# A change to a kernel

A Trainium2 kernel in Tile. Each change is traced through the code before it is run; then its result is given, and at the end why.

## The inputs

From the reference program:

~~~python
D_MODEL = 1024
BATCH = 1
SEQ = 1024
DEPTH = 1
GRID_W = 64
CTX_LEN = 256
HEAD_DIM = 64
ROPE_THETA = 10000.0
NORM_EPS = 1e-6
F32 = jnp.float32
A_HEADS = 4
A_QK = HEAD_DIM
A_V = 2 * HEAD_DIM
A_QBLOCK = 128
B_HEADS = 4
B_DK = HEAD_DIM // 2
B_DV = HEAD_DIM
B_GATE_RANK = 16
B_GATE_TAU = 16.0
B_CHUNK = 64
C_HEADS = 4
C_DH = HEAD_DIM
NA_ROWS = 8
NA_COLS = 16
A_WIDTH = A_HEADS * A_V
B_WIDTH = B_HEADS * B_DV
C_WIDTH = C_HEADS * C_DH
MIX_WIDTH = A_WIDTH + B_WIDTH + C_WIDTH
IN_SIZES = (A_HEADS * 2 * A_QK, A_HEADS * 2 * A_QK, A_WIDTH,
            B_HEADS * B_DK, B_HEADS * B_DK, B_WIDTH, B_WIDTH, 2 * B_GATE_RANK,
            C_WIDTH, C_WIDTH, C_WIDTH)
IN_WIDTH = sum(IN_SIZES)
N_GROUPS = 4
EXPERTS_PER_GROUP = 8
N_EXPERTS = N_GROUPS * EXPERTS_PER_GROUP
TOP_K = 2
EXPERT_HIDDEN = 512
MOE_BLOCK = 128
kernel_name = 'hybrid_prefix_diffusion_trunk'
_drawn_inputs = setup_inputs
def setup_inputs(seed: int = 0) -> dict:
    key = jax.random.key(seed)
    ks = jax.random.split(key, 23)
    D = D_MODEL
    def nrm(k, shape, s):
        return jax.random.normal(k, shape, F32) * s
    return {
        'x': nrm(ks[0], (BATCH, SEQ, D), 1.0),
        'c': nrm(ks[1], (BATCH, D), 1.0),
        'ctx': nrm(ks[2], (BATCH, CTX_LEN, D), 1.0),
        'c_ctx': nrm(ks[3], (D,), 1.0),
        'w_mod': nrm(ks[4], (DEPTH, D, 6 * D), 0.5 * D ** -0.5),
        'b_mod': nrm(ks[5], (DEPTH, 6 * D), 0.02),
        'norm1_g': 1.0 + nrm(ks[6], (DEPTH, D), 0.02),
        'norm2_g': 1.0 + nrm(ks[7], (DEPTH, D), 0.02),
        'w_in': nrm(ks[8], (DEPTH, D, IN_WIDTH), D ** -0.5),
        'w_out': nrm(ks[9], (DEPTH, MIX_WIDTH, D), MIX_WIDTH ** -0.5),
        'diff_lambda': nrm(ks[10], (DEPTH, 4, A_QK), 0.1),
        'diff_sub_g': 1.0 + nrm(ks[11], (DEPTH, A_V), 0.02),
        'gla_w_decay': nrm(ks[12], (DEPTH, 2, B_GATE_RANK, B_HEADS * B_DK), B_GATE_RANK ** -0.5),
        'gla_b_decay': nrm(ks[13], (DEPTH, 2, B_HEADS * B_DK), 0.1),
        'gla_norm_g': 1.0 + nrm(ks[14], (DEPTH, B_DV), 0.02),
        'na_rel_bias': nrm(ks[15], (DEPTH, C_HEADS, 2 * NA_ROWS - 1, 2 * NA_COLS - 1), 0.02),
        'w_router_group': nrm(ks[16], (DEPTH, D, N_GROUPS), D ** -0.5),
        'b_router_group': nrm(ks[17], (DEPTH, N_GROUPS), 0.01),
        'w_router_expert': nrm(ks[18], (DEPTH, D, N_EXPERTS), D ** -0.5),
        'b_router_expert': nrm(ks[19], (DEPTH, N_EXPERTS), 0.01),
        'w_expert_up': nrm(ks[20], (DEPTH, N_EXPERTS, D, 2 * EXPERT_HIDDEN), D ** -0.5),
        'w_expert_down': nrm(ks[21], (DEPTH, N_EXPERTS, EXPERT_HIDDEN, D), EXPERT_HIDDEN ** -0.5),
        'final_g': 1.0 + nrm(ks[22], (D,), 0.02),
    }
def setup_inputs(seed=0):
    import zlib
    import numpy as np
    out = dict(_drawn_inputs(seed))
    spreads = {}
    factors = {'norm1_g': 8.0,
     'norm2_g': 4.216,
     'diff_lambda': 3.938,
     'diff_sub_g': 29.65,
     'gla_w_decay': 2.784,
     'gla_b_decay': 7.327,
     'gla_norm_g': 8.0,
     'na_rel_bias': 184.585,
     'b_router_group': 21.416,
     'b_router_expert': 21.74,
     'final_g': 24.428}
    for name, (base, spread) in spreads.items():
        noise = np.random.default_rng([zlib.crc32(name.encode()), seed]).standard_normal(out[name].shape)
        drawn = base * np.exp(spread * noise) if base else spread * noise
        out[name] = jnp.asarray(drawn.astype(out[name].dtype))
    for name, factor in factors.items():
        out[name] = (out[name] * factor).astype(out[name].dtype)
    return out
~~~

## The kernel

This version passes the check below. Parts that the changes do not touch are left out, as marked.

~~~python
import numpy as np
from contextlib import ExitStack
import concourse.bass as bass
import concourse.tile as tile
from concourse import mybir
from concourse.bass import ds
F32 = mybir.dt.float32
F32R = mybir.dt.float32r
I32 = mybir.dt.int32
U32 = mybir.dt.uint32
AF = mybir.ActivationFunctionType
OP = mybir.AluOpType
AX = mybir.AxisListType
PSUM = bass.MemoryType.PSUM
DRAM = bass.MemoryType.DRAM
D = 1024
T = 1024
L = 256
TL = T + L
NT = 8
NTL = 10
EPS = 1e-6
E = 32
H = 512
CAP = 128
SP = 3
BP1, BET, BHT, BH2, BX1, BPEV = 2, 1, 1, 2, 2, 2
IH2 = 4
QENG = "avva"
ENG = "vvpvvppvapvapvvv"
W = [75.41, 40.8, 46.34, 55.14, 99.69, 109.74, 95.03]
RE = 7
RW = 34
# ... lines 34 to 46 stand in the diff
h.2.2 a.2.0 a.1.1 h.4.0 a.2.1 h.0.2 h.4.1 S.3.0 a.3.0 h.3.2 a.3.1 C.3 S.3.1 h.5.1 h.5.0 h.4.2 w a.4.1 S.3.4 h.6.1
# ... lines 48 to 54 stand in the diff
v.31 p3.6 place.4 router.5 nb.7 p2.6 norm2.6 ma.7 q1a.7 h0.6 h1.6 q0a.7 mb.7 q0b.7 table.4 q1b.7 choose.5 router.6
a0.7 h0.7 a1.7 rank.5 h1.7 norm2.7 choose.6 place.5 router.7 table.5 rank.6 place.6 H.7 choose.7 rank.7 table.6
place.7 table.7
"""
def body(nc, tc, d, tap=None, upto=None):
    tap = tap or {}
    ctx = ExitStack()
    def out_tap(name, ap):
        if name in tap:
            nc.sync.dma_start(tap[name], ap)
    def dmab(t, src):
        nc.sync.dma_start(t, src)
    G = ctx.enter_context(tc.tile_pool(name="G", bufs=1))
    DR = ctx.enter_context(tc.tile_pool(name="DR", bufs=1, space=DRAM))
    QS = DR.tile([4, 32, 8, T], F32, name="QS")
    KS = DR.tile([4, 32, 8, TL], F32, name="KS")
    VA = DR.tile([TL, 512], F32, name="VA")
    CQ = DR.tile([2, 128, T], F32, name="CQ")
    CK = DR.tile([2, 128, TL], F32, name="CK")
    VN = DR.tile([TL, 256], F32, name="VN")
    MR = DR.tile([2, 4, 512], F32, name="MR")
    H2 = DR.tile([T, D], F32, name="H2")
# ... lines 77 to 82 stand in the diff
        ri, vi = r.bitcast(I32), v.bitcast(I32)
        yield eng.tensor_scalar(ri, vi, -0.5, 1597463007.0, op0=OP.mult, op1=OP.add)
        for _ in range(3):
            yield eng.tensor_mul(t, r, r)
            if eng is nc.vector:
                yield eng.scalar_tensor_tensor(t, t, -0.5, v, op0=OP.mult, op1=OP.mult)
                yield eng.scalar_tensor_tensor(r, t, 1.5, r, op0=OP.add, op1=OP.mult)
            else:
                yield eng.tensor_mul(t, t, v)
                yield eng.tensor_scalar(t, t, -0.5, 1.5, op0=OP.mult, op1=OP.add)
                yield eng.tensor_mul(r, r, t)
    def eng(c):
        return {"v": nc.vector, "p": nc.gpsimd}[c]
    def copy(c, o, i):
        nc.scalar.copy(o, i) if c == "a" else eng(c).tensor_copy(o, i)
    def run(g):
        for _ in g:
            pass
    def rsqrt(v, r, t, eng=nc.vector):
        run(rsqrt_steps(v, r, t, eng))
    def bcast_rows(src_row_ap, n):
        return bass.AP(tensor=src_row_ap.tensor, offset=src_row_ap.offset, ap=[[0, 128], [1, n]])
# ... lines 105 to 109 left out
    wps = [None, WP.enter_context(tc.tile_pool(name="wa", bufs=1, side="right"))]
    BQ = ExitStack()
    bq = BQ.enter_context(tc.tile_pool(name="bq", bufs=1, side="right"))
    qbT = bq.tile([128, T], F32, name="qbT")
# ... lines 114 to 118 left out
    wps[0] = HP.enter_context(tc.tile_pool(name="wb", bufs=1))
# ... lines 120 to 123 left out
    def load_w(c0, later=False):
        wp = wps[turns.pop(0)]
        wh = wp.tile([128, 8, 256], F32R, name="wh")
        wl = wp.tile([128, 8, 256], F32R, name="wl")
        def parts():
            for z in range(2):
                s = slice(4 * z, 4 * z + 4)
# ... lines 131 to 133 left out
                nc.scalar.copy(wh[:, s], raw)
# ... lines 135 to 147 left out
    ps1 = P1.enter_context(tc.tile_pool(name="ps1", bufs=2, space=PSUM))
# ... lines 149 to 155 left out
    nc.scalar.activation(ce, cc, AF.Exp, scale=-1.0)
# ... lines 157 to 190 left out
        pr = ps1.tile([128, 512], F32, name="pt")
# ... lines 192 to 196 left out
    def mod_cols(i, a=None, row=None):
        pm = ps1.tile([128, 2, 2, 2], F32, name="pm", bufs=1)
        for m in range(2):
            for j in range(2):
                cs = slice(128 * j, 128 * j + 128)
# ... lines 202 to 230 left out
    def h_make(k, ci):
        t0, n = TCH[ci]
        s = 1 if ci == 2 else 0
        pt = ps1.tile([128, 512], F32, name="pt")
# ... lines 235 to 241 left out
    def qk_add(k, ci):
        t0, n = TCH[ci]
        ks = [int(x[0]) for x in pieces if int(x[1]) == ci]
# ... lines 245 to 253 left out
    rows, sums, wst = {}, {}, {}
# ... lines 255 to 287 left out
    for (c, ci), ps in pq.items():
# ... lines 289 to 315 left out
    st, late = {}, {}
    def proj_t(wh, wl, c, t0, n):
        ps = pj.tile([128, 512], F32, name="pj")
# ... lines 319 to 328 left out
        ps = pj.tile([128, 512], F32, name="pj")
# ... lines 330 to 358 left out
    def job_tok(dst, off):
        def f(wh, wl):
            for t in range(NTL):
                ps = yield from proj_k(wh, wl, t, 256)
                ev = st["p"].tile([128, 512], F32, name="e32")[:, :256]
# ... lines 364 to 381 left out
    def job_a(isq, p):
        def f(wh, wl):
            for t0, n in TCH[:2 if isq else 3]:
# ... lines 385 to 387 left out
                if t0 < T:
                    C_, S_ = st["cos"][:, t0:t0 + n], st["sin"][:, t0:t0 + n]
                    rs = []
                    for x, y, op in ((pa, pb, OP.subtract), (pb, pa, OP.add)):
                        t1 = st["p"].tile([128, 512], F32, name="t1")
                        t2 = st["p"].tile([128, 512], F32, name="t2")
# ... lines 394 to 401 left out
                for z, r in enumerate(rs):
# ... lines 403 to 411 left out
                    dst = QS if isq else KS
# ... lines 413 to 416 left out
    ST = ExitStack()
    def stage_a():
        ST.__exit__(None, None, None)
        ST2 = ST.enter_context(ExitStack())
        rp = ST2.enter_context(tc.tile_pool(name="rp", bufs=1))
# ... lines 422 to 430 left out
        w, job, before = nxt, job_rb, None
# ... lines 432 to 454 left out
        live = set(range(len(gens)))
# ... lines 456 to 466 left out
    mm = SM.enter_context(tc.tile_pool(name="mm", bufs=1))
    PB = ExitStack()
    pb = PB.enter_context(tc.tile_pool(name="pb", bufs=1, space=PSUM))
# ... lines 470 to 507 left out
        pt = pb.tile([128, 512], F32, name="pl", bufs=2)
        nc.tensor.transpose(pt[:32, :128], bmT, ident)
        rows = mm.tile([32, 128], F32, name="rows")
# ... lines 511 to 514 left out
    def gen_s():
        S1 = ExitStack()
        bs = S1.enter_context(tc.tile_pool(name="bs", bufs=1, side="right"))
# ... lines 518 to 550 left out
        bs = S2.enter_context(tc.tile_pool(name="bt", bufs=2, side="right"))
        grow = bs.tile([128, 256], F32, name="grow", bufs=1)
        dmab(grow, bass.AP(tensor=d["gla_g"].tensor, offset=d["gla_g"].offset, ap=[[0, 128], [0, 4], [1, 64]]))
# ... lines 554 to 594 left out
                cur = bs.tile([128, 64], F32, name="s0")
# ... lines 596 to 606 left out
        for n_, (z, (c0, c1, seq)) in enumerate(flat):
# ... lines 608 to 627 left out
    def gen_l():
# ... lines 629 to 641 left out
        def prep(g, lv, hm, n_):
# ... lines 643 to 645 left out
            if hm:
# ... lines 647 to 650 left out
                ev = eqt.rearrange("p (n u i) -> p n u i", u=2, i=hm)
# ... lines 652 to 682 left out
        def products(g, lv, hm, K, Q):
# ... lines 684 to 689 left out
            if hm <= 32:
                x_ = 1 if hm == 32 else 0
                pl = pb.tile([128, 512], F32, name="pl", bufs=2)[:, :GT * 128].rearrange("p (a b) -> p a b", b=32)
                for c in range(GT):
                    for j in range(4):
                        s0, t0 = c * 128 + 32 * j, c * 128 + 32 * (j ^ x_)
# ... lines 696 to 708 left out
            else:
                pl = pb.tile([128, 512], F32, name="pl", bufs=2).rearrange("p (a b) -> p a b", b=64)
                for c in range(GT):
                    for u in range(2):
                        s0, t0 = c * 128 + 64 * u, c * 128 + 64 * (1 - u)
# ... lines 714 to 757 left out
        def readout(g):
# ... lines 759 to 771 left out
            def turn(cg, c):
                pt = pb.tile([128, 512], F32, name="pl", bufs=2)
# ... lines 774 to 776 left out
            for c in range(GT):
                cg = g * GT + c
                o3 = oB[:, c, :].rearrange("p (a b) -> p a b", b=64)
# ... lines 780 to 792 left out
        for n_, (g, lv, hm) in enumerate(levels):
# ... lines 794 to 809 left out
    def gen_c():
# ... lines 811 to 863 left out
                s = c2.tile([128, 640], F32, name="cs", bufs=3)
# ... lines 865 to 876 left out
        def trans(hp_, w, j):
            s = prob[hp_, w][j]
            pt = pc.tile([128, 640], F32, name="cps")
# ... lines 880 to 900 left out
        for n_ in range(len(pairs) + 2):
# ... lines 902 to 916 left out
    def mrow(i):
        return bass.AP(tensor=mrf.tensor, offset=mrf.offset + i * D, ap=[[0, 128], [1, D]])
# ... lines 919 to 921 left out
    def wout_part(k, hi, lo, raw):
        wout_hi(k, hi, raw)
        wout_lo(k, hi, lo, raw)
    def wout_lo(k, hi, lo, raw):
        nc.vector.tensor_sub(lo[:, k, :], raw, hi[:, k, :].bitcast(F32))
    def wout_hi(k, hi, raw):
        nc.scalar.copy(hi[:, k, :], raw)
    def wout_early(row):
        hi = wps[1].tile([128, 8, 256], F32R, name="wh").rearrange("p (k a) f -> p k (a f)", k=2)
        lo = wps[1].tile([128, 8, 256], F32R, name="wl").rearrange("p (k a) f -> p k (a f)", k=2)
        for k in range(2):
# ... lines 933 to 937 left out
            eng(ENG[13]).tensor_mul(raw, raw, m2)
            wout_part(k, hi, lo, raw)
        return hi, lo
    def wout(row):
        o3 = late["o3"]
        hi = o3.tile([128, 2, D], F32R, name="whh")
        lo = o3.tile([128, 2, D], F32R, name="whl")
        for k in range(2):
            raw = o3.tile([128, D], F32, name="raw", bufs=2)
            dmab(raw, d["w_out"][row + 128 * k:row + 128 * k + 128, :])
            eng(ENG[14]).tensor_mul(raw, raw, late["m2"])
            wout_part(k, hi, lo, raw)
        return hi, lo
    def gen_o(rows_of, hi, lo, last=False):
        o1, x1 = late["o1"], late["x1"]
        for t in range(NT):
            mix = rows_of(t)
            mh = o1.tile([128, 2, 128], F32R, name="mh", bufs=2)
            ml = o1.tile([128, 2, 128], F32R, name="ml", bufs=2)
            nc.scalar.copy(mh, mix)
            eng(ENG[15]).tensor_sub(ml, mix, mh.bitcast(F32))
            for n in range(2):
                cs = slice(512 * n, 512 * n + 512)
                ps = pj.tile([128, 512], F32, name="pj")
                for k in range(2):
                    nc.tensor.matmul(ps, lhsT=mh[:, k, :], rhs=hi[:, k, cs], start=(k == 0), stop=False)
                    nc.tensor.matmul(ps, lhsT=mh[:, k, :], rhs=lo[:, k, cs], start=False, stop=False)
                    nc.tensor.matmul(ps, lhsT=ml[:, k, :], rhs=hi[:, k, cs], start=False, stop=(k == 1))
                nc.vector.tensor_add(x1[:, t, cs], ps, x1[:, t, cs])
                if last and n:
                    nc.scalar.dma_start(X1[t * 128:(t + 1) * 128, :], x1[:, t, :])
                yield 1.3
    Xp = tc.tile_pool(name="Xp", bufs=1)
    rws, early = [], []
    Rp = ExitStack()
    A = ExitStack()
    O1 = ExitStack()
    qtl = {}
    def load_q(t, g):
        q = qtl[t, g] = late["aq"].tile([128, 2, 4, 128], F32R, name="aq")
        for z in range(2):
            src = QS[2 * z:2 * z + 2].rearrange("z i q t -> (z i) q t")[:, 4 * g:4 * g + 4, t * 128:(t + 1) * 128]
            for half in range(2):
                dmab(q[64 * half:64 * half + 64, z].bitcast(F32), src)
    def last_steps():
        ST.__exit__(None, None, None)
        HP.__exit__(None, None, None)
        late["xp"] = xp = Xp.__enter__()
        late["tabs"] = (xp.tile([128, 192], F32, name="iot"), xp.tile([128, 2, NT], F32, name="gate"),
                        xp.tile([128, NT, 9], F32, name="gmx"), xp.tile([128, 2, NT], F32, name="eid"),
# ... lines 988 to 994 stand in the diff
        late["aq"] = A.enter_context(tc.tile_pool(name="aq", bufs=2))
        late["o1"] = o1 = O1.enter_context(tc.tile_pool(name="o1", bufs=1))
        late["x1"] = x1 = O1.enter_context(tc.tile_pool(name="x1", bufs=1)).tile([128, NT, D], F32, name="x1")
        for t in range(NT):
            dmab(x1[:, t, :], d["x"][t * 128:(t + 1) * 128, :])
    def load_a():
        aps = late["aps"]
        late["kk"] = kk = [aps[i // 2].tile([128, TL], F32R, name=f"ak{i}") for i in range(8)]
        late["va"] = va = [aps[h].tile([128, NTL, 128], F32, name=f"av{h}") for h in range(4)]
        vsrc = VA.rearrange("(t p) f -> p t f", p=128)
        load_q(0, 0)
        for h in range(4):
            for i in (2 * h, 2 * h + 1):
                dmab(kk[i].bitcast(F32), KS.rearrange("z i q t -> (z i) q t")[:, i, :])
            dmab(va[h], vsrc[:, :, 128 * h:128 * h + 128])
# ... lines 1010 to 1018 left out
    mixC = McS.__enter__().tile([128, 2, T], F32, name="mixC")
    CS = ExitStack()
    c2 = CS.enter_context(tc.tile_pool(name="c2", bufs=2, side="right"))
    pc = CS.enter_context(tc.tile_pool(name="pc", bufs=2, space=PSUM))
    merge((main, W[5]), (gen_c(), W[6]))
    out_tap("mixB", mixB.rearrange("p t j q -> p j t q"))
    out_tap("mixC", mixC)
    CS.__exit__(None, None, None)
    O3 = ExitStack()
    late["o3"] = O3.enter_context(tc.tile_pool(name="o3", bufs=1, side="right"))
# ... lines 1029 to 1038 left out
    if upto == "o1":
        nc.sync.dma_start(d["out"], X1)
# ... lines 1041 to 1044 left out
    xp, kk, va = late["xp"], late["kk"], late["va"]
    iot, gate, gmx, eid, rk, sidx, gidx, sido, gido, bexp, novt, lg, run_, acc, g01 = late["tabs"]
    dmab(iot, d["iota"])
    cio, cio99, cgrp = iot[:, 0:128], iot[:, 128:160], iot[:, 160:192]
    V = nc.vector
    a2 = A.enter_context(tc.tile_pool(name="a2", bufs=2))
# ... lines 1051 to 1053 left out
    rws.extend(Rp.enter_context(tc.tile_pool(name=f"rw{i}", bufs=1, side="right")) for i in range(RE))
# ... lines 1055 to 1062 left out
    dmab(lamv, bass.AP(tensor=dl.tensor, offset=dl.offset, ap=[[0, 128], [64, 4], [1, 64]]))
# ... lines 1064 to 1114 left out
    def ring():
        rws.append(rws.pop(0))
        return rws[-1].tile([128, D], F32, name="wraw")
# ... lines 1118 to 1136 left out
        nc.scalar.activation(p_, u.s[m], AF.Exp, bias=u.nm[:, m:m + 1], accum_out=accu)
    def a_mix(u):
        nm, (p0, p1) = u.nm, u.p
# ... lines 1140 to 1142 left out
    def a_trans(u, c0, nn):
        if c0 == 0:
            u.eT = a2.tile([128, TL], F32, name="eT", bufs=BET)
        pt = apt()
# ... lines 1147 to 1162 left out
    class Til:
# ... lines 1164 to 1167 left out
        def small(self, name, shape, bufs=2):
            return w2.tile([128] + shape, F32, name=name, bufs=bufs)
        def norm(self, a=0, b=4):
            ss = self.ss[:, :, a:b]
            v = self.small("nv", [4])[:, :b - a]
            r = self.small("nr", [2, 4])[:, :, :b - a]
            W = self.eng
            if W is V:
                yield V.scalar_tensor_tensor(v, ss[:, 1], EPS, ss[:, 1], op0=OP.mult, op1=OP.mult)
                yield V.scalar_tensor_tensor(v, ss[:, 0], 1.0 / 128, v, op0=OP.mult, op1=OP.add)
            else:
                yield W.tensor_mul(v, ss[:, 1], ss[:, 1])
                yield W.tensor_scalar(v, v, EPS, None, op0=OP.mult)
                yield W.tensor_scalar(r[:, 1], ss[:, 0], 1.0 / 128, None, op0=OP.mult)
                yield W.tensor_add(v, v, r[:, 1])
            yield from rsqrt_steps(v, r[:, 0], r[:, 1], W)
            for h in range(a, b):
                yield W.tensor_scalar(self.oA[:, h, :], self.oA[:, h, :], r[:, 0, h - a:h - a + 1], None, op0=OP.mult)
        def mixt(self, a=0, b=4):
# ... lines 1187 to 1189 left out
            pt = apt()
# ... lines 1191 to 1196 left out
            cs = slice(128 * a, 128 * b)
            nc.scalar.activation(self.m[:, cs], pt[:, cs], AF.Copy, scale=gsub)
            nc.scalar.copy(self.mh[:, cs], self.m[:, cs])
        def low(self, a=0, b=4, eng=nc.gpsimd):
            cs = slice(128 * a, 128 * b)
            eng.tensor_sub(self.ml[:, cs], self.m[:, cs], self.mh[:, cs].bitcast(F32))
        def proj_heads(self, ps, n, k0, k1):
            cs = slice(512 * n, 512 * n + 512)
# ... lines 1205 to 1209 left out
        def add_x1(self, ps, n):
# ... lines 1211 to 1213 left out
            cs = slice(512 * n, 512 * n + 512)
# ... lines 1215 to 1217 left out
        def proj(self, n, ps=None):
            ps = apt()[:, :256] if ps is None else ps
            cs = slice(256 * n, 256 * n + 256)
# ... lines 1221 to 1225 left out
            if self.t < NT - 2:
                ev = self.small("pev", [256], BPEV)
# ... lines 1228 to 1253 left out
        def late_h2(self):
            h2, x, r = self.h2, self.x1, self.r2[:, 0:1]
            rows = slice(self.t * 128, (self.t + 1) * 128)
# ... lines 1257 to 1265 left out
        def ht(self, g, pt=None, eng=None):
            if g == 0:
                self.hT = w2.tile([128, D], F32, name="hT", bufs=BHT).rearrange("p (a b) -> p a b", a=8)
            pt = apt() if pt is None else pt
# ... lines 1270 to 1331 left out
        def table(self, pt, out=None):
# ... lines 1333 to 1357 left out
    man.enter_context(tc.manual_schedule(engines={ET.PE, ET.DVE, ET.Activation}))
    t4, t5, t6, t7 = tl[4:]
    raws = {}
    for i in range(DRAIN):
# ... lines 1362 to 1378 left out
        if 8 <= i < 8 + RE:
            early.append(rws[i - 8].tile([128, D], F32, name="wraw"))
            e_, k_ = divmod(i - 8, 8)
# ... lines 1382 to 1415 left out
        if "rank" in todo:
            t_ = todo["rank"]
# ... lines 1418 to 1421 left out
        if "router" in todo:
            t_ = todo["router"]
# ... lines 1424 to 1438 left out
    def last_step(what, n):
        t_ = tl[min(n, NT - 1)]
        if what in ("s0", "s1"):
# ... lines 1442 to 1446 left out
        elif what in ("x0", "x1"):
# ... lines 1448 to 1450 left out
        elif what in ("T0", "T4"):
# ... lines 1452 to 1472 left out
        elif what in ("p0", "p1", "p2", "p3"):
# ... lines 1474 to 1480 left out
        elif what in ("a0", "a1"):
            t_.add_x1(St[0], int(what[1]))
        elif what in ("h0", "h1"):
# ... lines 1484 to 1490 left out
        elif what == "rank":
            t_.rank(places[n])
        elif what == "place":
            run(t_.place())
        elif what == "table":
            t_.table(apt(), sidx if n == 7 else None)
    for x in LAST.split():
        what, n = x.split(".")
        last_step(what, int(n))
    def slot_rows(s_, g_):
        V.tensor_scalar(g_, s_, 1024 * 8 + T - 1, None, op0=OP.bitwise_and)
    V.tensor_scalar(g01, sidx[:, 0:2], T - 1, None, op0=OP.bitwise_and)
    slot_rows(sidx, gidx)
    ptot = apt()[:, :E]
# ... lines 1505 to 1508 left out
    if upto == "out":
        out_tap("lg", lg)
        out_tap("H2", H2)
    O2.__exit__(None, None, None)
    def overflow_tables(cid):
        def bc(ap2, n):
            return ap2[:, :, None].to_broadcast([128, NT, n])
        def rt_(name, shape, dt=F32, bufs=1):
            return e1.tile([128] + shape, dt, name=name, bufs=bufs)
        ge = rt_("ge", [NT, 4])
        V.tensor_tensor(ge, lg[:, :, 0:4], bc(gmx[:, :, 0], 4), op=OP.subtract)
# ... lines 1520 to 1523 left out
        V.tensor_reduce(pg, ge, axis=AX.X, op=OP.add)
# ... lines 1525 to 1532 left out
        ds_ = rt_("ds", [NT])
        V.tensor_scalar(ds_, dd, 1.0, None, op0=OP.add)
# ... lines 1535 to 1537 left out
        V.tensor_mul(gate[:, 0, :], ds_, pg)
# ... lines 1539 to 1541 left out
        V.tensor_mul(gate[:, 1, :], ds_, pg)
        yield
        ci32 = rt_("ci32", [E], I32)
        V.tensor_scalar(ci32, run_, 127.0, None, op0=OP.add)
        yield
        V.tensor_scalar(ci32, ci32, 7, None, op0=OP.arith_shift_right)
        yield
        ob = rt_("ob", [E])
        V.tensor_copy(ob, ci32)
        yield
        V.tensor_scalar(ob, ob, -1.0, 0.0, op0=OP.add, op1=OP.max)
        yield
        oin = rt_("oin", [E])
        one_ = rt_("one_", [E])
        nc.gpsimd.memset(one_, 1.0)
        yield
        V.tensor_tensor_scan(oin, one_, ob, 0.0, op0=OP.mult, op1=OP.add)
        yield
# ... lines 1560 to 1566 stand in the diff
                        op=OP.is_le)
        yield
        bs = e1.tile([1, NOV], F32, name="bs")
        V.tensor_reduce(bs, be, axis=AX.X, op=OP.add)
        yield
        V.tensor_scalar(bs, bs, float(E - 1), None, op0=OP.min)
        yield
        V.tensor_copy(bexp, bs)
        yield
        OH = rt_("OH", [NT, E])
        col = rt_("col", [2, NT])
        for j in range(2):
            V.tensor_tensor(OH, cio99[:, None, :].to_broadcast([128, NT, E]), bc(eid[:, j, :], E), op=OP.is_equal)
            yield
            V.tensor_tensor(OH, OH, oex[:, None, :].to_broadcast([128, NT, E]), op=OP.mult)
            yield
            V.tensor_reduce(col[:, j, :], OH, axis=AX.X, op=OP.add)
            yield
        ri = rt_("ri", [2, NT], I32)
        rq = rt_("rq", [2, NT])
        sl = rt_("sl", [2, NT])
        V.tensor_copy(ri, rk)
        yield
        V.tensor_scalar(ri, ri, 7, None, op0=OP.arith_shift_right)
# ... lines 1591 to 1593 left out
        V.scalar_tensor_tensor(sl, rq, -128.0, rk, op0=OP.mult, op1=OP.add)
# ... lines 1595 to 1597 left out
        V.tensor_scalar(rq, rq, 0.0, -999.0, op0=OP.is_equal, op1=OP.mult)
# ... lines 1599 to 1601 left out
        ptab = pe.tile([128, 4, 128], F32, name="ept")
        ptf = ptab.rearrange("p a b -> p (a b)")[:, :NOV]
        hot = {}
        for n_ in range(2 * NT + 2):
            if n_ > 1:
                m_ = n_ - 2
                nc.tensor.matmul(ptf, lhsT=hot[m_][0], rhs=hot[m_][1], start=(m_ == 0), stop=(m_ == 2 * NT - 1))
            if n_ < 2 * NT:
                j, t = divmod(n_, NT)
                hot[n_] = rt_("ohr", [128], bufs=3), rt_("ohc", [NOV], bufs=3)
                V.tensor_scalar(hot[n_][0], cio, sl[:, j, t:t + 1], None, op0=OP.is_equal)
                yield
                V.tensor_scalar(hot[n_][1], cio[:, :NOV], col[:, j, t:t + 1], cid[:, j, t:t + 1], op0=OP.is_equal, op1=OP.mult)
                yield
        V.tensor_scalar(sido, ptf, 8192.0, None, op0=OP.add)
        yield
        slot_rows(sido, gido)
    Ex = ExitStack()
    rws = [Ex.enter_context(tc.tile_pool(name=f"rw{i}", bufs=1)) for i in range(RE, RW)] + rws
    sp = Ex.enter_context(tc.tile_pool(name="sp", bufs=SP))
    e1 = Ex.enter_context(tc.tile_pool(name="e1", bufs=1))
    e2 = Ex.enter_context(tc.tile_pool(name="e2", bufs=2))
    pe = Ex.enter_context(tc.tile_pool(name="pe", bufs=2, space=PSUM))
    pd = Ex.enter_context(tc.tile_pool(name="pd", bufs=1, space=PSUM))
    m5 = e1.tile([128, D], F32, name="m5")
    xgs = [e1.tile([128, D], F32, name=f"xg{i}") for i in range(2)]
    gU, gU01, sU = gidx.bitcast(U32), g01.bitcast(U32), sidx.bitcast(U32)
    def e_load(src, n):
        out = []
        for kk in range(n):
            out.append(ring())
            nc.sync.dma_start(out[kk], src[:, kk, :])
        return out
    def split(raw):
        hi = sp.tile([128, D], F32R, name="whi")
        lo = sp.tile([128, D], F32R, name="wlo")
        nc.scalar.copy(hi, raw)
        nc.vector.tensor_sub(lo, raw, hi.bitcast(F32))
        return hi, lo
    def e_gather(gi_, xg):
        nc.gpsimd.indirect_dma_start(out=xg, out_offset=None, in_=H2,
                                     in_offset=bass.IndirectOffsetOnAxis(ap=gi_, axis=0),
                                     bounds_check=T - 1, oob_is_err=False)
    def x_tiles():
        return (e2.tile([128, 8, 128], F32R, name="xh", bufs=1), e2.tile([128, 8, 128], F32R, name="xl", bufs=1))
    def e_turn(src, n, h, l, g):
        pt = pe.tile([128, 4, 128], F32, name="ept")
        for i in range(4):
            nc.tensor.transpose(pt[:, i, :], src[:, (4 * g + i) * 128:(4 * g + i + 1) * 128], ident)
        gs = slice(4 * g, 4 * g + 4)
        nc.scalar.copy(h[:, gs, :], pt)
        nc.vector.tensor_sub(l[:, gs, :], pt, h[:, gs, :].bitcast(F32))
    def e_mm(ps, k, nk, w, a):
        hi, lo = w
        ah, al = a
        for n in range(2):
            cs = slice(512 * n, 512 * n + 512)
            nc.tensor.matmul(ps[:, cs], lhsT=ah[:, k, :], rhs=hi[:, cs], start=(k == 0), stop=False)
            nc.tensor.matmul(ps[:, cs], lhsT=ah[:, k, :], rhs=lo[:, cs], start=False, stop=False)
            nc.tensor.matmul(ps[:, cs], lhsT=al[:, k, :], rhs=hi[:, cs], start=False, stop=(k == nk - 1))
    def e_silu(pu):
        sg = e2.tile([128, 512], F32, name="sg", bufs=1)
        nc.scalar.activation(sg, pu[:, 0:512], AF.Sigmoid)
        nc.vector.tensor_mul(sg, sg, pu[:, 0:512])
        nc.vector.tensor_mul(sg, sg, pu[:, 512:])
        return sg
    def a_tiles():
        return (e2.tile([128, 4, 128], F32R, name="ah", bufs=1), e2.tile([128, 4, 128], F32R, name="al", bufs=1))
# ... lines 1670 to 1683 stand in the diff
        kind, e = blocks[b]
        if j < RE:
            loaded[j] = early[j]
        else:
            loaded[j] = ring()
# ... lines 1689 to 1707 stand in the diff
        for j in range(RW):
            load_tile(j)
# ... lines 1710 to 1723 stand in the diff
        e_turn(xgs[0], 8, *xs[0], 1)
        for j in range(1, SP):
            split_next(j)
        e_gather(gU[:, 2:3], xgs[0])
        nc.scalar.dma_start(m5, mrow(3))
        cid2 = e1.tile([128, 2, NT], F32, name="cid2")
# ... lines 1730 to 1745 stand in the diff
                ps = (pe.tile([128, D], F32, name="epu"), None)[0] if kind == 0 else pd.tile([128, D], F32, name="epy")
# ... lines 1747 to 1823 stand in the diff
    ctx.close()
LAM_INIT = 0.8 - 0.6 * 1.0
_SIZES = (512, 512, 512, 128, 128, 256, 256, 32, 256, 256, 256)
_OFF = [0]
for _s in _SIZES:
    _OFF.append(_OFF[-1] + _s)
def _columns():
    o = dict(zip(("qa", "ka", "va", "qb", "kb", "vb", "rb", "gb", "qn", "kn", "vn"), _OFF))
    r = np.arange
    def rot(base):
        out = []
        for p in range(2):
            for lo in (0, 16):
                for q in range(4):
                    b = base + (4 * p + q) * 64
                    out += [b + lo + r(16), b + 32 + lo + r(16)]
# ... lines 1840 to 1844 left out
    for _, c in parts:
        offs.append(n)
        n += len(c)
    return np.concatenate([c for _, c in parts]), tuple(offs)
PERM, OFFS = _columns()
def _constants():
    f4 = np.float32
    p = np.arange(128)
    c = {"ident": np.eye(128, dtype=f4)}
    inv = np.power(f4(10000.0), -(np.arange(16, dtype=f4) / f4(16))).astype(f4)
    t = np.arange(T)
    ang = np.concatenate([(t // 64).astype(f4)[:, None] * inv, (t % 64).astype(f4)[:, None] * inv], 1).T.astype(f4)
# ... lines 1857 to 1860 left out
    for hm in (1, 2, 4, 8, 16):
        r = p[:, None] % 32
        masks.append((r // (2 * hm) == q[None] // (2 * hm)) & (r // hm != q[None] // hm))
# ... lines 1864 to 1866 left out
    for w in range(8):
# ... lines 1868 to 1870 left out
        rs, cs = np.clip(r - 4, 0, 8), np.clip(q - 8, 0, 48)
        kr, kc = r0 + np.arange(12), c0 + np.arange(32)
        okr = (kr[None] >= rs[:, None]) & (kr[None] < rs[:, None] + 8)
        okc = (kc[None] >= cs[:, None]) & (kc[None] < cs[:, None] + 16)
# ... lines 1875 to 1877 left out
    c["iota"] = np.tile(np.concatenate([io, io[:E] - 99, io[:E] // 8 - 99]), (128, 1)).astype(f4)
# ... lines 1879 to 1881 left out
def prepare(x, c, ctx, c_ctx, w_mod, b_mod, norm1_g, norm2_g, w_in, w_out, diff_lambda, diff_sub_g, gla_w_decay,
            gla_b_decay, gla_norm_g, na_rel_bias, w_router_group, b_router_group, w_router_expert, b_router_expert,
            w_expert_up, w_expert_down, final_g):
# ... lines 1885 to 1929 left out
~~~

## The check

Each version is built for the chip and then run in the instruction-level simulator with its race detector on. The run must end, and the outputs must be finite and agree with the reference within bounds. A version can fail by a data race, a semaphore race, a deadlock, NaN or inf, wrong values, a read of memory that it has not written, or a refusal by the build. The simulator fills memory that was never written with NaN and refuses most reads of bytes that still belong to an earlier tile. Tile gives a tile its slot at its first write; tiles of one tag take their slots in the order in which the code first writes them, while other ready work may be reordered; a deadlock over slots is found when the kernel is built. The race detector takes semaphore waits and drains, with what follows from them, as order. Queue order serves between TensorE's matmuls and transposes, except in the row-tile case below; on another engine it does not order a compute instruction's write after an earlier compute instruction's read, whatever the distance. It also counts as data races, when nothing orders them, two engines on one PSUM bank and 32-partition quadrant, reads included; two matmuls from different row tiles of one tiling mode into one bank and quadrant; and two Pool instructions in which different Q7 cores both read or both write the same 16 partitions, the cores being counted from each operand's start partition. A wait on an engine's compute instruction covers its earlier compute instructions. Most reads of SBUF or PSUM bytes last written under another tensor's name are refused, padding included.

## Change 1, to the kernel above

~~~diff
--- before.py
+++ after.py
@@ -34,13 +34,13 @@
 NOV = 16
 TCH = [(0, 512), (512, 512), (1024, 256)]
 NSLOT = (E + NOV) * CAP
+HOLD = 2
 def stage_names():
     return ["mod", "proj", "b", "c", "a", "out", "route", "moe"]
 LAGS = dict(norm=1, mixt=3, p0=4, p1=5, p2=6, p3=7, norm2=7, ht0=8, ht1=9, router=10, rank=12, table=14)
 DRAIN = 30
 LATE = 3
 HL = 1
-XE = 4
 START = """
 Lx.0.4 Lm.0 Lx.4.8 R.0 Lm.1 Lw q.3 q.2 q.1 C.0 q.0 x.0.4 w q.5 q.6 q.7 q.4 h.0.0 x.4.8 a.0.0
 R.1 h.1.0 Lx.8.10 C.1 q.9 h.2.0 h.3.1 Lm.2 R.2 q.8 h.0.1 h.1.1 x.8.10 Lm.3 C.2 h.2.1 h.3.0 a.1.0 a.0.1 h.1.2
@@ -48,7 +48,6 @@
 S.3.2 a.4.0 h.6.0 a.5.0 h.7.0 a.4.2 a.1.2 h.7.1 a.2.2 a.6.0 a.7.0 h.6.2 h.5.2 a.6.1 h.7.2 S.3.3 S.3.6 S.3.5 a.3.2 a.7.1
 a.5.1 a.5.2 N a.7.2 a.6.2 S.3.7 a.0.2
 """
-FINAL = "t2 s0 s1 r01 o0 t3 o1 r23 t4 t5 o2 r45 t7 t6 o4 u5 r6 r7 o7 o3 o6"
 LAST = """
 s0.30 T0.28 table.3 m.29 s1.30 x1.30 T4.28 p2.5 T8.28 T0.29 x0.30 v.28 s0.31 T4.29 s1.31 m.30 x0.31 T8.29 router.4
 choose.4 p3.5 mixt.6 v.29 norm2.5 T0.30 T8.30 x1.31 m.31 T4.30 v.30 p0.6 na.7 rank.4 T0.31 T4.31 T8.31 h0.5 h1.5 p1.6
@@ -77,6 +76,7 @@
     X1 = DR.tile([T, D], F32, name="X1")
     YS = DR.tile([2 * T, D], F32, name="YS")
     TB = DR.tile([NSLOT, 1], I32, name="TB")
+    GTE = [DR.tile([T, 1], F32, name=f"GTE{i}") for i in range(HOLD)]
     ident = G.tile([128, 128], F32, name="ident")
     dmab(ident, d["ident"])
     def rsqrt_steps(v, r, t, eng):
@@ -988,7 +988,7 @@
                         xp.tile([128, 2, NT], F32, name="rk"), xp.tile([128, E], I32, name="sidx"),
                         xp.tile([128, E], I32, name="gidx"), xp.tile([128, NOV], I32, name="sido"),
                         xp.tile([128, NOV], I32, name="gido"), xp.tile([1, NOV], I32, name="bexp"),
-                        xp.tile([1, 1], I32, name="novt"), xp.tile([128, NT, 36], F32, name="lg"),
+                        xp.tile([1, 2], I32, name="novt"), xp.tile([128, NT, 36], F32, name="lg"),
                         xp.tile([128, E], F32, name="run"), xp.tile([128, E], F32, name="acc"),
                         xp.tile([128, 2], I32, name="g01"))
         late["aps"] = [A.enter_context(tc.tile_pool(name=f"ap{h}", bufs=1)) for h in range(4)]
@@ -1560,7 +1560,9 @@
         oex = rt_("oex", [E])
         V.tensor_sub(oex, oin, ob)
         yield
-        V.tensor_copy(novt, oin[0:1, E - 1:E])
+        V.tensor_copy(novt[:, 0:1], oin[0:1, E - 1:E])
+        yield
+        V.tensor_scalar(novt[:, 1:2], oin[0:1, E - 1:E], 1.0, None, op0=OP.min)
         yield
         be = e1.tile([1, NOV, E], F32, name="be")
         V.tensor_tensor(be, oin[0:1, None, :].to_broadcast([1, NOV, E]), cio[0:1, :NOV, None].to_broadcast([1, NOV, E]),
@@ -1670,14 +1672,19 @@
     def e_scatter(py, si_, last=False):
         y = e2.tile([128, D], F32, name="y", bufs=2)
         if last:
-            nc.vector.tensor_mul(y, py, m5)
+            nc.scalar.copy(y[:, 0:512], py[:, 0:512])
+            nc.vector.tensor_copy(y[:, 512:], py[:, 512:])
         else:
             nc.scalar.copy(y, py)
-            nc.gpsimd.tensor_mul(y, y, m5)
+        return y_scatter(y, si_)
+    def y_scatter(y, si_):
         return nc.gpsimd.indirect_dma_start(out=YS, out_offset=bass.IndirectOffsetOnAxis(ap=si_, axis=0),
                                             in_=y, in_offset=None, bounds_check=2 * T - 1, oob_is_err=False)
-    blocks = [x for e in range(E) for x in ((0, e), (1, e - 1)) if x[1] >= 0] + [(1, E - 1)]
+    ME = E - HOLD
+    blocks = [x for e in range(ME) for x in ((0, e), (1, e - 1)) if x[1] >= 0] + [(1, ME - 1)]
+    blocks += [(kind, e) for kind in range(2) for e in range(ME, E)]
     stream = [(b, k) for b, (kind, e) in enumerate(blocks) for k in range((8, 4)[kind])]
+    NM = 12 * ME
     loaded, pieces, xs, sgs, acts, scat = {}, {}, {}, {}, {}, []
     def load_tile(j):
         b, k = stream[j]
@@ -1689,19 +1696,91 @@
             src = (d["w_up"], d["w_down"])[kind][e, 128 * k:128 * k + 128, :]
             (nc.gpsimd if RW - LATE <= j < RW else nc.sync).dma_start(loaded[j], src)
     def split_next(j):
-        if j < len(stream):
+        if j < NM:
             pieces[j] = split(loaded.pop(j))
             if j + RW < len(stream):
                 load_tile(j + RW)
-    xts = []
-    def load_ends():
-        for t in range(XE):
-            load_x1(t, nc.gpsimd)
-    def load_x1(t, eng):
+            else:
+                fill()
+    def fill():
+        if wants:
+            wants.pop(0)()
+    xts, dgs, fgs = [], [], []
+    def kept():
         x2 = ring()
         rws.pop()
+        return x2
+    def load_x1(t, eng):
+        x2 = kept()
         eng.dma_start(x2, X1[t * 128:(t + 1) * 128, :])
         xts.append(x2)
+    def small(name, shape):
+        return e1.tile([128] + shape, F32, name=name)
+    gm = small("gm", [2, NT])
+    gs = small("gs", [HOLD])
+    Ph = []
+    def held_gates():
+        hold, few, held = small("hold", [2, NT]), small("few", [2, NT]), small("held", [HOLD, NT])
+        V.tensor_scalar(few, rk, float(CAP), None, op0=OP.is_lt)
+        yield
+        V.tensor_mul(few, few, gate)
+        yield
+        V.tensor_copy(gm, gate)
+        yield
+        nc.gpsimd.memset(gs, 0.0)
+        for i in range(HOLD):
+            V.tensor_scalar(hold, eid, float(ME + i - 99), None, op0=OP.is_equal)
+            yield
+            V.tensor_mul(hold, hold, few)
+            yield
+            V.tensor_sub(gm, gm, hold)
+            yield
+            V.tensor_add(held[:, i, :], hold[:, 0, :], hold[:, 1, :])
+            yield
+            nc.gpsimd.dma_start(GTE[i].rearrange("(t p) o -> p (t o)", p=128), held[:, i, :])
+        tk, tok = small("tk", [HOLD]), small("tok", [HOLD, NT])
+        V.tensor_copy(tk, gidx[:, ME:E])
+        yield
+        for i in range(HOLD):
+            V.tensor_scalar(tok[:, i, :], cio[:, :NT], -128.0, tk[:, i:i + 1], op0=OP.mult, op1=OP.add)
+            yield
+        for _ in range(12):
+            yield
+        for i in range(HOLD):
+            nc.gpsimd.indirect_dma_start(out=gs[:, i:i + 1], out_offset=None, in_=GTE[i],
+                                         in_offset=bass.IndirectOffsetOnAxis(ap=gU[:, ME + i:ME + i + 1], axis=0),
+                                         bounds_check=T - 1, oob_is_err=False)
+            yield
+        held_tok.append(tok)
+    def held_places(i):
+        Ph.append(kept().bitcast(F32R).rearrange("p (t q) -> p t q", t=NT))
+        for t in range(NT):
+            nc.gpsimd.tensor_scalar(Ph[i][:, t, :], cio, held_tok[0][:, i, t:t + 1], None, op0=OP.is_equal)
+    def load_y(t, j):
+        yts[t, j] = ring()
+        dmab(yts[t, j], YS[j * T + t * 128:j * T + (t + 1) * 128, :])
+    def load_fg():
+        fgs.append(kept())
+        dmab(fgs[0], bcast_rows(d["final_g"], D))
+    ygs = []
+    ywants = [lambda t=t, j=j: load_y(t, j) for t in range(NT) for j in range(2)]
+    wants = [lambda t=t: load_x1(t, nc.sync) for t in range(NT)] + [lambda i=i: held_places(i) for i in range(HOLD)]
+    wants += ywants[:14] + [lambda: ygs.append(kept())] + ywants[14:] + [lambda: ygs.append(kept()), load_fg]
+    held_tok = []
+    def turn32(src, n, dst, g):
+        pt = pe.tile([128, 4, 128], F32, name="ept")
+        for i in range(4):
+            nc.tensor.transpose(pt[:, i, :], src[:, (4 * g + i) * 128:(4 * g + i + 1) * 128], ident)
+        (nc.vector.tensor_copy if g else nc.scalar.copy)(dst[:, 4 * g:4 * g + 4, :], pt)
+    def mm32(ps, k, nk, w, a):
+        for n in range(2):
+            cs = slice(512 * n, 512 * n + 512)
+            nc.tensor.matmul(ps[:, cs], lhsT=a[:, k, :], rhs=w[:, cs], start=(k == 0), stop=(k == nk - 1))
+    def scatter(i_):
+        for p_ in scat:
+            tc.declare_no_dep(i_.ins, p_.ins, reason="rows of other tokens or choices")
+        scat.append(i_)
+    yts, ys_ = {}, {}
     with tc.manual_schedule(engines={ET.PE, ET.DVE, ET.Activation, ET.Pool}):
         e_gather(gU01[:, 0:1], xgs[0])
         e_gather(gU01[:, 1:2], xgs[1])
@@ -1710,14 +1789,18 @@
         extra = {}
         for b, (kind, e) in enumerate(blocks):
             j0 = stream.index((b, 0))
-            if kind == 1:
-                before = j0 - 4 if e < E - 1 else j0 - HL
+            if kind == 1 and e < ME:
+                before = j0 - 4 if e < ME - 1 else j0 - 2
                 extra.setdefault(before, []).append(("h", e, 0))
-            if kind == 0 and e:
+            if kind == 0 and 0 < e < ME:
                 prev = max(i for i in range(b) if blocks[i][0] == 0)
                 jn = stream.index((prev + 1, 0)) if prev + 1 < b else j0
                 extra.setdefault(jn + (1 if jn < j0 else 0), []).append(("x", e, 0))
                 extra.setdefault(jn + (2 if jn < j0 else 0), []).append(("x", e, 1))
+            if kind == 0 and e >= ME:
+                jn = NM - (6, 2)[e - ME]
+                extra.setdefault(jn, []).append(("x", e, 0))
+                extra.setdefault(jn + 1, []).append(("x", e, 1))
         xs[0] = x_tiles()
         split_next(0)
         e_turn(xgs[0], 8, *xs[0], 0)
@@ -1730,16 +1813,21 @@
         nc.scalar.dma_start(cid2, d["dest"])
         side_work = iter(())
         ps = None
-        for j, (b, k) in enumerate(stream):
+        for j, (b, k) in enumerate(stream[:NM]):
             kind, e = blocks[b]
             for what, e_, g in extra.get(j, ()):
                 if what == "h":
                     acts[e_] = a_tiles()
                     e_turn(sgs.pop(e_), 4, *acts[e_], 0)
                 else:
-                    if g == 0:
-                        xs[e_] = x_tiles()
-                    e_turn(xgs[e_ % 2], 8, *xs[e_], g)
+                    if e_ >= ME:
+                        if e_ == ME and g == 0:
+                            xs[ME], xs[E - 1] = (a.bitcast(F32) for a in x_tiles())
+                        turn32(xgs[e_ % 2], 8, xs[e_], g)
+                    else:
+                        if g == 0:
+                            xs[e_] = x_tiles()
+                        e_turn(xgs[e_ % 2], 8, *xs[e_], g)
                     if g == 1 and e_ + 2 < E:
                         e_gather(gU[:, e_ + 2:e_ + 3], xgs[e_ % 2])
             if k == 0:
@@ -1747,77 +1835,154 @@
             e_mm(ps, k, (8, 4)[kind], pieces.pop(j), xs[e] if kind == 0 else acts[e])
             if (b, k) == (8, 0):
                 side_work = overflow_tables(cid2)
+            if (b, k) == (30, 0):
+                side_work = held_gates()
             next(side_work, None)
             if kind == 0 and k == 7:
                 sgs[e] = e_silu(ps)
             split_next(j + SP)
             if kind == 1 and k == 3:
-                i_ = e_scatter(ps, sU[:, e:e + 1], e == E - 1)
-                for p_ in scat:
-                    tc.declare_no_dep(i_.ins, p_.ins, reason="rows of other tokens or choices")
-                scat.append(i_)
-                if e == E - 3:
-                    load_ends()
+                scatter(e_scatter(ps, sU[:, e:e + 1], e == ME - 1))
+                if e == ME - 6:
+                    z_ = ring()
+                    nc.gpsimd.memset(z_, 0.0)
+                    for e_ in range(ME, E):
+                        scatter(y_scatter(z_, sU[:, e_:e_ + 1]))
         for _ in side_work:
             pass
-    for t in range(XE, NT):
-        load_x1(t, nc.sync)
-    fg = ring()
-    rws.pop()
-    dmab(fg, bcast_rows(d["final_g"], D))
-    nov = nc.values_load(novt[0:1, 0:1], min_val=0, max_val=NOV)
-    with tc.For_i(0, nov, 1) as i:
-        ev = nc.values_load(bexp[0:1, ds(i, 1)], engines=[mybir.EngineType.SP], min_val=0, max_val=E - 1)
-        gcol = e2.tile([128, 1], I32, name="gcol")
-        scol = e2.tile([128, 1], I32, name="scol")
-        nc.vector.tensor_copy(gcol, gido[:, ds(i, 1)])
-        nc.vector.tensor_copy(scol, sido[:, ds(i, 1)])
-        e_gather(gcol.bitcast(U32), xgs[0])
-        x, act = x_tiles(), a_tiles()
-        for g in range(2):
-            e_turn(xgs[0], 8, *x, g)
-        pu = pe.tile([128, D], F32, name="epu")
-        for k, w in enumerate(e_load(d["w_up"][ds(ev, 1)].rearrange("o (k p) f -> p (o k) f", p=128), 8)):
-            e_mm(pu, k, 8, split(w), x)
-        e_turn(e_silu(pu), 4, *act, 0)
-        py = pd.tile([128, D], F32, name="epy")
-        for k, w in enumerate(e_load(d["w_down"][ds(ev, 1)].rearrange("o (k p) f -> p (o k) f", p=128), 4)):
-            e_mm(py, k, 4, split(w), act)
-        e_scatter(py, scol.bitcast(U32))
-    if upto == "out":
-        for n_, t_ in (("gate", gate), ("sidx", sidx), ("gidx", gidx), ("sido", sido), ("gido", gido), ("novt", novt), ("bexp", bexp)):
-            out_tap(n_, t_)
-    yts = []
-    for t in range(NT):
-        yts.append((ring(), ring()))
-        for j in range(2):
-            dmab(yts[t][j], YS[j * T + t * 128:j * T + (t + 1) * 128, :])
-    s3 = e2.tile([128, NT], F32, name="s3", bufs=1)
-    r3 = e2.tile([128, 2, NT], F32, name="r3", bufs=1)
-    def f_step(what, ts):
-        t = ts[0]
-        xt, y0, y1 = xts[t], *yts[t]
-        a, b = ts[0], ts[-1] + 1
-        if what == "s":
-            nc.vector.scalar_tensor_tensor(xt, y0, gate[:, 0, t:t + 1], xt, op0=OP.mult, op1=OP.add)
-        elif what == "t":
-            nc.scalar.activation(y0, y0, AF.Copy, scale=gate[:, 0, t:t + 1])
-            nc.gpsimd.tensor_add(xt, xt, y0)
-        if what in "st":
-            nc.vector.scalar_tensor_tensor(xt, y1, gate[:, 1, t:t + 1], xt, op0=OP.mult, op1=OP.add)
+        s3 = small("s3", [NT])
+        r3 = small("r3", [2, NT])
+        pu, pys, a32, hl_ = {}, {}, {}, {}
+        def pre(t):
+            y0, y1 = yts[t, 0], yts[t, 1]
+            nc.scalar.activation(y0, y0, AF.Copy, scale=gm[:, 0, t:t + 1])
+            V.scalar_tensor_tensor(y0, y1, gm[:, 1, t:t + 1], y0, op0=OP.mult, op1=OP.add)
+            V.tensor_mul(y0, y0, m5)
+            V.tensor_add(xts[t], xts[t], y0)
+        def up(e, ks):
+            if ks[0] == 0:
+                pu[e] = pe.tile([128, D], F32, name="epu")
+            for k in ks:
+                mm32(pu[e], k, 8, loaded.pop(NM + 8 * (e - ME) + k), xs[e])
+                fill()
+        def hidden(e):
+            sgs[e] = e_silu(pu[e])
+        def turn_hidden(e):
+            if e == ME:
+                a32[ME], a32[E - 1] = (a.bitcast(F32) for a in a_tiles())
+            turn32(sgs[e], 4, a32[e], 0)
+        def down(e):
+            pys[e] = (pd.tile([128, D], F32, name="epy"), pe.tile([128, D], F32, name="epu"))[0] if e == ME else \
+                pe.tile([128, D], F32, name="epu")
+            for k in range(4):
+                mm32(pys[e], k, 4, loaded.pop(NM + 8 * HOLD + 4 * (e - ME) + k), a32[e])
+                fill()
+        def result(e):
+            i, py = e - ME, pys[e]
+            yg = ygs[i]
+            hi, lo = sp.tile([128, D], F32R, name="whi"), sp.tile([128, D], F32R, name="wlo")
+            hl_[e] = hi, lo
+            for n in range(2):
+                cs = slice(512 * n, 512 * n + 512)
+                V.scalar_tensor_tensor(yg[:, cs], py[:, cs], gs[:, i:i + 1], m5[:, cs], op0=OP.mult, op1=OP.mult)
+                nc.scalar.copy(hi[:, cs], yg[:, cs])
+                V.tensor_sub(lo[:, cs], yg[:, cs], hi[:, cs].bitcast(F32))
+            ys_[e] = e2.tile([128, D], F32, name="y", bufs=2)
+            nc.scalar.copy(ys_[e], py)
+        pss = {}
+        def place_held(n_, t):
+            ps = pss[t] = (pd.tile([128, D], F32, name="epy"), None)[0] if n_ % 3 == 2 else pe.tile([128, D], F32, name="epu")
+            for n in range(2):
+                cs = slice(512 * n, 512 * n + 512)
+                for m, (e, z) in enumerate((e, z) for e in range(ME, E) for z in range(2)):
+                    nc.tensor.matmul(ps[:, cs], lhsT=Ph[e - ME][:, t, :], rhs=hl_[e][z][:, cs], start=(m == 0),
+                                     stop=(m == 2 * HOLD - 1))
+        def add_held(t):
+            V.tensor_add(xts[t], pss[t], xts[t])
+            nc.scalar.activation(yts[t, 0], xts[t], AF.Square, accum_out=s3[:, t:t + 1])
+        def norm(a, b, eng_):
+            v = s3[:, a:b]
+            eng_.tensor_scalar(v, v, 1.0 / D, EPS, op0=OP.mult, op1=OP.add)
+            rsqrt(v, r3[:, 0, a:b], r3[:, 1, a:b], eng_)
+        def store(t):
+            V.scalar_tensor_tensor(xts[t], xts[t], r3[:, 0, t:t + 1], fgs[0], op0=OP.mult, op1=OP.mult)
+            nc.sync.dma_start(d["out"][t * 128:(t + 1) * 128, :], xts[t])
+        up(ME, range(8))
+        pre(0)
+        hidden(ME)
+        up(E - 1, range(2))
+        turn_hidden(ME)
+        up(E - 1, range(2, 8))
+        pre(1)
+        pre(2)
+        pre(3)
+        hidden(E - 1)
+        down(ME)
+        turn_hidden(E - 1)
+        pre(4)
+        result(ME)
+        down(E - 1)
+        pre(5)
+        pre(6)
+        pre(7)
+        result(E - 1)
+        for n_, t in enumerate(range(NT)):
+            place_held(n_, t)
+        for t in (0, 1, 2):
+            add_held(t)
+        norm(0, 2, nc.gpsimd)
+        add_held(3)
+        norm(2, 4, nc.gpsimd)
+        add_held(4)
+        store(0)
+        store(1)
+        add_held(5)
+        norm(4, 6, nc.gpsimd)
+        store(2)
+        store(3)
+        add_held(6)
+        add_held(7)
+        store(4)
+        store(5)
+        norm(6, 8, V)
+        store(6)
+        store(7)
+    again = nc.values_load(novt[0:1, 1:2], min_val=0, max_val=1)
+    with tc.For_i(0, again, 1):
+        for e in range(ME, E):
+            y_scatter(ys_[e], sU[:, e:e + 1])
+        nov = nc.values_load(novt[0:1, 0:1], min_val=0, max_val=NOV)
+        with tc.For_i(0, nov, 1) as i:
+            ev = nc.values_load(bexp[0:1, ds(i, 1)], engines=[mybir.EngineType.SP], min_val=0, max_val=E - 1)
+            gcol = e2.tile([128, 1], I32, name="gcol")
+            scol = e2.tile([128, 1], I32, name="scol")
+            nc.vector.tensor_copy(gcol, gido[:, ds(i, 1)])
+            nc.vector.tensor_copy(scol, sido[:, ds(i, 1)])
+            e_gather(gcol.bitcast(U32), xgs[0])
+            x, act = x_tiles(), a_tiles()
+            for g in range(2):
+                e_turn(xgs[0], 8, *x, g)
+            pu_ = pe.tile([128, D], F32, name="epu")
+            for k, w in enumerate(e_load(d["w_up"][ds(ev, 1)].rearrange("o (k p) f -> p (o k) f", p=128), 8)):
+                e_mm(pu_, k, 8, split(w), x)
+            e_turn(e_silu(pu_), 4, *act, 0)
+            py = pd.tile([128, D], F32, name="epy")
+            for k, w in enumerate(e_load(d["w_down"][ds(ev, 1)].rearrange("o (k p) f -> p (o k) f", p=128), 4)):
+                e_mm(py, k, 4, split(w), act)
+            e_scatter(py, scol.bitcast(U32))
+        for t in range(NT):
+            xt, y0, y1 = ring(), ring(), ring()
+            dmab(xt, X1[t * 128:(t + 1) * 128, :])
+            for j, y in enumerate((y0, y1)):
+                dmab(y, YS[j * T + t * 128:j * T + (t + 1) * 128, :])
+            V.tensor_scalar(y0, y0, gate[:, 0, t:t + 1], None, op0=OP.mult)
+            V.scalar_tensor_tensor(y0, y1, gate[:, 1, t:t + 1], y0, op0=OP.mult, op1=OP.add)
+            V.tensor_mul(y0, y0, m5)
+            V.tensor_add(xt, xt, y0)
             nc.scalar.activation(y0, xt, AF.Square, accum_out=s3[:, t:t + 1])
-        elif what == "r":
-            nc.vector.tensor_scalar(s3[:, a:b], s3[:, a:b], 1.0 / D, EPS, op0=OP.mult, op1=OP.add)
-            rsqrt(s3[:, a:b], r3[:, 0, a:b], r3[:, 1, a:b])
-        elif what == "o":
-            nc.vector.scalar_tensor_tensor(xt, xt, r3[:, 0, t:t + 1], fg, op0=OP.mult, op1=OP.mult)
-        elif what == "u":
-            nc.scalar.activation(xt, xt, AF.Copy, scale=r3[:, 0, t:t + 1])
-            nc.gpsimd.tensor_mul(xt, xt, fg)
-        if what in "ou":
+            norm(t, t + 1, V)
+            V.scalar_tensor_tensor(xt, xt, r3[:, 0, t:t + 1], fgs[0], op0=OP.mult, op1=OP.mult)
             nc.sync.dma_start(d["out"][t * 128:(t + 1) * 128, :], xt)
-    for w in FINAL.split():
-        f_step(w[0], [int(x) for x in w[1:]])
     Ex.__exit__(None, None, None)
     Rp.__exit__(None, None, None)
     Xp.__exit__(None, None, None)
~~~

### Trace

1. The hunks in order:
 - `HOLD = 2` is added; `XE` and `FINAL` go.
 - `GTE` is two DRAM tiles of [T, 1].
 - `novt` grows to [1, 2], and overflow_tables writes its second column.
 - `e_scatter` loses the `m5` multiply and calls `y_scatter`. `blocks` becomes 30 main experts (ME = 30) and then up 30, up 31, down 30, down 31. NM = 360.
 - `split_next` ends in `fill()`. New are `kept`, `held_gates`, `held_places`, the `wants` list, `turn32` and `mm32`.
 - The `extra` timing changes: `"h"` for expert 29 at `j0 - 2`, and `"x"` for experts 30 and 31 at `NM - (6, 2)[e - ME]`.
 - The main loop gains the held gates, the zero scatters and the bitcast x tiles. A tail in the manual schedule follows, using tags `epu`, `epy`, `ept`, `y`, `whi`, `wlo`. The overflow loop is nested in `For_i(0, again, 1)`.

2. Stream numbers. The main blocks hold 30·8 + 30·4 = 360 pieces. The last ones are up 29 at j = 344..351, down 28 at 352..355 and down 29 at 356..359. Stream length is 384 with the held 24.

3. `held_gates`. Gates are masked by `eid == ME+i-99`, which matches `cio99` holding io − 99. `few` uses rk < 128, matching `rq`'s shift by 7. The generator starts at block 30 (down 14, j = 184). It has 3 + 8 + 1 + 2 + 12 + 2 = 28 yields, so `held_tok` is filled long before `held_places`. `GTE[i]` gets all T rows before the gather, and `gs` is set to 0 first. Replacing `side_work` at j = 184 would drop the overflow generator if it had not ended. It started at j = 52 and so has 132 resumptions; the printed part has well under that, though some lines are left out. No fault shown.

4. Ring slots. At down 24, k = 3 (j = 307), `z_ = ring()` takes the slot of raw piece 311, which is not split yet. The memset waits on Pool for split(311), made on Scalar and Vector at j = 308. Nothing there needs Pool's later work, so this resolves. From split 350 on, `fill()` runs ten times: eight x1 loads and two `held_places`. That leaves 24 slots holding raw 360..383. The tail fills 19 more wants from 24 calls, and each slot's raw has just been read by `mm32`. Closed.

5. Values in the tail. `tok` is token − 128t, and an empty slot is at least 8192 − 896, so it matches nothing. Zero scatters write the held rows of YS before they are loaded. Without overflow every YS row is written. With overflow the early `load_y` would read unwritten rows; whether these inputs overflow cannot be read from the code.

6. Timing of the `"h"` entry. For down 29, j0 = 356 and `before = j0 - 4 if e < ME - 1 else j0 - 2` gives 354. For expert 30, `jn = NM - (6, 2)[e - ME]` also gives 354. Blocks are visited in order, so extra[354] = [h 29, x 30 g0] and extra[355] = [x 30 g1]. Extras run before `e_mm` of the same j.

 Question: can h 29 run while down 28 still has pieces 354 and 355 to multiply? `acts[e_] = a_tiles()` asks for `ah` and `al`, each with `bufs=1`. The old `ah` is acts[28], whose last reader is `e_mm` at j = 355 (k = 3). So the Scalar copy `nc.scalar.copy(h[:, gs, :], pt)` of h 29 waits for the matmuls of j = 355. The wait alone is harmless if TensorE reaches them.

7. TensorE's order there, under `tc.manual_schedule(engines={ET.PE, ET.DVE, ET.Activation, ET.Pool})`, read as holding these engines to the order of the code:
 - j = 354: transposes of h 29 into an `ept` tile, call it P; transposes of x 30 g0 into the next, Q; matmuls 354.
 - j = 355: transposes of x 30 g1 into a third `ept` tile; matmuls 355.

 The pool is `pe = ... bufs=2`, and both `e_turn` and `turn32` ask for `ept` with no override, so there are two slots. The third tile needs P or Q released.

8. Can P be released? Its readers are the Scalar copy into the new `ah` and the Vector subtraction into `al`. Both wait for acts[28] to be released, that is for matmuls 355. Can Q be released? Its reader is `turn32`'s `nc.scalar.copy` for g = 0, which stands behind the blocked h 29 copy on Scalar. So the g1 transposes wait for a slot that needs matmuls 355, and matmuls 355 stand behind those transposes on TensorE. That is a cycle.

9. Does anything break it? The passing code used `j0 - HL` with HL = 1, so its last h entry stood before only the final matmul of the preceding down block. No later `ept` request lay between it and that matmul. For other experts `j0 - 4` falls inside the following up block, after the previous down block has ended. Regular x turns need `xh`, whose readers ended with the previous up block. Only expert 29 combines an early h with two x turns ahead of the matmul that frees `ah`. PSUM offers no third slot: `ept` 2 banks, `epu` 4 and `epy` 2 make 8, all that the Trainium skill's PSUM page gives per partition. The cycle stands if TensorE keeps code order.

10. The remaining places. The `place_held` tiles 3 to 7 wait for `add_held`, which Vector reaches on its own, so there is no cycle. The extra `epu` tile in `(pd.tile(...), pe.tile(...))[0]` is never written and takes no slot. `mm32` has fp32 on both sides, which is legal. `result` and `add_held` each take one PSUM input on Vector, within that page's limit of one.

 In the dynamic part, both `y` slots hold `ys_[30]` and `ys_[31]`, read in the outer loop, while the inner `e_scatter` asks for a new `y`. Whether the slot can be freed inside the loop is not shown. It would be a second slot deadlock if not.

11. Weighing. The certain fault is the slot cycle at j = 354..355: `ah` with one buffer, `ept` with two, and x 30 g1 ahead of the last matmul of down 28. It does not depend on data, and the build finds it before any simulation. The unwritten YS rows would come only with overflow, later. The forecast is a deadlock at the build.

Verdict before the run: it deadlocks (chance of passing: 8 in 100).

### Result

The version deadlocked.

~~~text
DeadlockException: Deadlock detected!
Tile wraw_15305 (needed by I-15306, InstTensorScalarPtr from kernel.py::1758) is waiting for a slot of tag 'wraw' (without tag= or offset=, a tile's tag is its name) of pool 'rw19' (bufs=1); all of that tag's slots are held by wraw_14782.
Tile ah_15260 (needed by I-15267, InstTensorCopy from kernel.py::1654) is waiting for a slot of tag 'ah' (without tag= or offset=, a tile's tag is its name) of pool 'e2' (bufs=1); all of that tag's slots are held by ah_15174.
Tile ept_15289 (needed by I-15290, InstMatmult from kernel.py::1773) is waiting for a slot of tag 'ept' (without tag= or offset=, a tile's tag is its name) of pool 'pe' (bufs=2); all of that tag's slots are held by ept_15262, ept_15271.
Tile wraw_15287 (needed by I-15288, InstDMACopy from kernel.py::1715) is waiting for a slot of tag 'wraw' (without tag= or offset=, a tile's tag is its name) of pool 'rw18' (bufs=1); all of that tag's slots are held by wraw_14770.
Tile wraw_15485 (needed by I-15486, InstDMACopy from kernel.py::65) is waiting for a slot of tag 'wraw' (without tag= or offset=, a tile's tag is its name) of pool 'rw5' (bufs=1); all of that tag's slots are held by wraw_15084.
If the tiles on a line above must be live at the same time, raise bufs= for their tag or give some of them another tag.
  line 2091, in kernel: with tile.TileContext(nc) as tc:
~~~

## Trying a fix

Step 8 found it: `ept_15289` waits for `ept_15262` and `ept_15271`, `ah_15260` for `ah_15174`; the `wraw` lines follow. The `"h"` entry must stand after x 30 g0. Step 10's `y` slots, likely held through the outer loop, need the same care: ring slots carry `ys_`.

~~~diff
--- before.py
+++ after.py
@@ -1791,5 +1791,5 @@
             j0 = stream.index((b, 0))
             if kind == 1 and e < ME:
-                before = j0 - 4 if e < ME - 1 else j0 - 2
+                before = j0 - 4 if e < ME - 1 else j0 - HL
                 extra.setdefault(before, []).append(("h", e, 0))
             if kind == 0 and 0 < e < ME:
@@ -1888,5 +1888,5 @@
                 nc.scalar.copy(hi[:, cs], yg[:, cs])
                 V.tensor_sub(lo[:, cs], yg[:, cs], hi[:, cs].bitcast(F32))
-            ys_[e] = e2.tile([128, D], F32, name="y", bufs=2)
+            ys_[e] = kept()
             nc.scalar.copy(ys_[e], py)
         pss = {}
~~~

At 355 the h turn takes the second `ept` slot, and x 30 g1 reuses that of g0, whose Scalar copy now stands first. Matmuls 355 can follow. The wants run out in `down(ME)`, so `kept()` takes the slots of pieces 379 and 380 after their matmuls, leaving 19 ring slots for the inner loop's 12 loads. Open risks are overflow, with unwritten rows of `YS`, and the nested loops. Chance of passing: 70 in 100.

The patched version passed the check.

The run confirms the move of h 29 to 355 together with `ys_[e] = kept()`, in the build and the simulator; the patched version was not run on a chip. It cures the deadlock and gives up one piece's lead for the h 29 turn. The `ys_` edit was not tested alone, so the run does not prove that tag `y` would have deadlocked. No other printed place is shown to need mending.

## Why change 1 failed

The deciding rule comes from the message, with `bufs=1` and `bufs=2` in the code: a tile waits for a free slot of its tag, and where `tc.manual_schedule` holds TensorE to the order of the code, a request made on TensorE ahead of the matmuls on which the release of every slot of that tag depends can never be met. Before the change, these lines were free of the cycle: no `ept` request stood between the last h turn and the final matmul of the preceding down block.

On a chip. The build stops while the instructions are being ordered, so no program exists and nothing reaches a chip.

The trace in hindsight. Steps 6 to 8 decided it, and the result bears out the reading of manual order that step 7 assumed.

Step 3 rested partly on left-out lines. Step 3 is not contradicted by the run. Step 5's doubt about overflow did not stop the patched version. The check fails a read of memory that was not written, so the pass speaks against overflow with these inputs. It does not cover inputs that overflow: the patch leaves the early `load_y` as it was. Step 10's doubt about tag `y` stays unsettled: the failing build names no `y` tile, and the patched version takes `ys_` out of that tag.

To carry over. When a hand-ordered schedule moves a step that refills a `bufs=1` tile ahead of the matmuls still reading the old one, take the tiles of each tag requested before those matmuls whose readers wait for that refill or stand behind it on their engine, and count them against that tag's `bufs`. A tile whose reader stands ahead of the refill and can run does not count: after the patch the tile of x 30 g0 is such a one.
